# A change to a kernel

A Trainium2 kernel in Tile. Each change is traced through the code before it is run; then its result is given, and at the end why.

## The inputs

From the reference program:

~~~python
D_MODEL = 2048
BATCH = 1
SEQ = 256
DEPTH = 2
N_MIXERS = 2
N_RET_LAYERS = (DEPTH + 1) // 2
N_MLA_LAYERS = DEPTH // 2
EPS = 1e-6
ROPE_BASE = 10000.0
BLOCK = 128
RET_HEADS = 8
RET_DK = D_MODEL // RET_HEADS
RET_DV = 2 * RET_DK
RET_WIDTH = RET_HEADS * RET_DV
RET_QK = RET_HEADS * RET_DK
RET_IN = 2 * RET_QK + 2 * RET_WIDTH
MLA_HEADS = 16
MLA_NOPE = 128
MLA_ROPE = 64
MLA_V = 128
MLA_Q_RANK = 512
MLA_KV_RANK = 512
MLA_WIDTH = MLA_HEADS * MLA_V
MLA_IN = MLA_Q_RANK + MLA_KV_RANK + MLA_ROPE + MLA_WIDTH
DEPTH_2 = 1
HEAD_DIM = 64
A_HEADS = 8
A_WIDTH = A_HEADS * HEAD_DIM
CHUNK = 128
B_WIDTH = 768
CONV_WIDTH = 3
DILATION_PATTERNS = ((128, 1), (512, 4), (2048, 16))
C_HEADS_PER_PATTERN = 4
C_HEADS = C_HEADS_PER_PATTERN * len(DILATION_PATTERNS)
C_WIDTH = C_HEADS * HEAD_DIM
D_MIX = A_WIDTH + B_WIDTH + C_WIDTH
PROJ_SIZES = (A_WIDTH, A_WIDTH, B_WIDTH, B_WIDTH, B_WIDTH, C_WIDTH, C_WIDTH, C_WIDTH)
D_IN_PROJ = sum(PROJ_SIZES)
D_FF = 4 * D_MODEL
def setup_inputs(seed=0):
    out = dict(first_inputs(seed))
    for name, value in second_inputs(seed + 1).items():
        if name != "x":
            out[name + "_2"] = value
    return out
def setup_inputs(seed=0):
    import zlib
    import numpy as np
    out = dict(_drawn_inputs(seed))
    spreads = {}
    factors = {'ada_b': 4.454,
     'ret_gn_g': 4.329,
     'mla_q_norm_g': 8.0,
     'mla_kv_norm_g': 8.0,
     'attn_norm_2': 2.737,
     'q_norm_2': 41.705,
     'k_norm_2': 38.638,
     'mlp_norm_2': 11.439,
     'sgu_b_2': 4.865}
    for name, (base, spread) in spreads.items():
        noise = np.random.default_rng([zlib.crc32(name.encode()), seed]).standard_normal(out[name].shape)
        drawn = base * np.exp(spread * noise) if base else spread * noise
        out[name] = jnp.asarray(drawn.astype(out[name].dtype))
    for name, factor in factors.items():
        out[name] = (out[name] * factor).astype(out[name].dtype)
    return out
~~~

## The kernel

This version passes the check below. Parts that the changes do not touch are left out, as marked.

~~~python
import math
from collections import deque
from contextlib import ExitStack
import numpy as np
import concourse.bass as bass
import concourse.tile as tile
from concourse import mybir
from concourse._compat import with_exitstack
F32 = mybir.dt.float32
BF16 = mybir.dt.bfloat16
F32R = mybir.dt.float32r
I32 = mybir.dt.int32
AF = mybir.ActivationFunctionType
ALU = mybir.AluOpType
AX = mybir.AxisListType
FRAC = 0.9
RPOOL = 2
MPOOL = 1
QW = 3
LEAD = 6
ON_PE = (2, 5, 8, 11, 13, 15)
IDLE = 3
G_STEPS = [(2, 2)] * 6 + [(1, 2), (1, 4)]
GROUPS = [2] * 8
P = 128
D = 2048
S = 256
MT = 2
KT = D // P
EPS = 1e-6
NEG = -1e30
RH, RDK, RDV = 8, 256, 512
MH, NOPE, ROPE, MV = 16, 128, 64, 128
MLA_SCALE = (NOPE + ROPE) ** -0.5
CH, HD = 12, 64
DFF = 4 * D
TWO_PI = 2.0 * math.pi
MAGIC = 12582912.0
def _pi_parts():
    parts, rest = [], TWO_PI
    for _ in range(3):
        m, e = math.frexp(rest)
        p = math.floor(m * 256.0) / 256.0 * 2.0**e
        parts.append(p)
        rest -= p
    parts.append(float(np.float32(rest)))
    return parts
@with_exitstack
def tile_model(ctx: ExitStack, tc: tile.TileContext, A: dict, out: bass.AP):
    nc = tc.nc
    V, SC, G, PE, SY = nc.vector, nc.scalar, nc.gpsimd, nc.tensor, nc.sync
    const = ctx.enter_context(tc.tile_pool(name="const", bufs=1))
    raws = ctx.enter_context(tc.tile_pool(name="raws", bufs=6))
    wspl = ctx.enter_context(tc.tile_pool(name="wspl", bufs=3))
    heap = ctx.enter_context(tc.tile_pool(name="heap", bufs=10))
    xpool = ctx.enter_context(tc.tile_pool(name="xpool", bufs=4))
    work = ctx.enter_context(tc.tile_pool(name="work", bufs=1))
    small = ctx.enter_context(tc.tile_pool(name="small", bufs=1))
    psA = ctx.enter_context(tc.tile_pool(name="psA", bufs=1, space=bass.MemoryType.PSUM))
    psT = ctx.enter_context(tc.tile_pool(name="psT", bufs=2, space=bass.MemoryType.PSUM))
    acc_i = [0]
    def acc_tile(name, which=None):
        acc_i[0] = 1 - acc_i[0] if which is None else which
        return psA.tile([P, MT, 512], F32, name=name, tag=f"acc{acc_i[0]}")
    def tp_tile(name):
        return psT.tile([P, 512], F32, name=name, tag="tp")
    def mm_tile(name):
        return psT.tile([P, 512], F32, name=name, tag="mm")
    def heap_T(name):
        return heap.tile([P, 2, 4, S], F32R, name=name, tag="T")
    ident = const.tile([P, P], F32, name="ident")
    cst = work.tile([16, P], F32, name="cst", tag="sf", bufs=2)
    SY.dma_start(cst, A["c"].rearrange("o (r p) -> (o r) p", p=P))
    SC.dma_start(ident, A["k_ident"])
    x = [xpool.tile([P, MT, 512], F32, name=f"x{n}", tag="x") for n in range(4)]
    for n in range(4):
        SY.dma_start(x[n], A["x"][0, :, n * 512:(n + 1) * 512].rearrange("(m p) d -> p m d", p=P))
    st1 = work.tile([P, P], F32, name="st1", tag="v")
# ... lines 79 to 81 left out
    ones = const.tile([P, P], F32, name="ones")
    V.memset(ones, 1.0)
    mhalf = const.tile([P, 32], F32, name="mhalf")
    V.memset(mhalf, -0.5)
    cact = const.tile([P, KT], F32, name="cact")
# ... lines 87 to 89 left out
    cols1 = const.tile([P, 96], F32, name="cols1")
    tp = tp_tile("tp_cols")
    PE.transpose(tp[:, 0:96], st1[0:96], ident[0:96, 0:96])
    SC.activation(cols1, tp[:, 0:96], AF.Copy)
    ngc = [cols1[:, 0:16], cols1[:, 16:32]]
    shb = [cols1[:, 32:48], cols1[:, 64:80]]
    scb = [cols1[:, 48:64], cols1[:, 80:96]]
    def rstd_of(dst, total, scale):
        n = dst.shape[-1] if len(dst.shape) == 2 else None
        t = small.tile(list(total.shape), F32, name="rs_t", tag="rs_t", bufs=2)
        V.tensor_scalar(out=t, in0=total, scalar1=scale, scalar2=EPS, op0=ALU.mult, op1=ALU.add)
        m = mhalf[:, 0:n] if n is not None else mhalf[:, 0:total.shape[1] * total.shape[2]].rearrange(
            "p (a b) -> p a b", a=total.shape[1])
        G.tensor_tensor(out=dst, in0=t, in1=m, op=ALU.pow)
    uid = [0]
    def nm(s):
        uid[0] += 1
        return f"{s}_{uid[0]}"
    last_pe = [None]
    def in_order(ins):
        if last_pe[0] is not None:
            tc.add_manual_dep(ins.ins, last_pe[0].name,
                              mybir.DependencyInfo(mybir.DependencyClass.NoSync, mybir.DependencyReason.DATA),
                              reason="in_order")
        last_pe[0] = ins.ins
        return ins
    bg = deque()
    bg_due, bg_rate = [0.0], [0.0]
    def bg_step(n):
        bg_due[0] += n
        while bg_due[0] >= 1 and bg:
            bg_due[0] -= 1
            bg.popleft()()
        if not bg:
            bg_due[0] = 0.0
    def bg_all():
        while bg:
            bg.popleft()()
    lanes = {}
    lane_turn, ticks = [0], [0]
    def spawn(gen, lane="main", urgent=False, wait=1):
        q = lanes.setdefault(lane, deque())
        if urgent and q:
            q.insert(1, [gen, wait])
        else:
            q.append([gen, wait])
    def tick():
        ticks[0] += 1
        for q in lanes.values():
            if q:
                q[0][1] -= 1
        names = [n for n in lanes if lanes[n] and lanes[n][0][1] <= 0]
        if names:
            lane_turn[0] += 1
            q = lanes[names[lane_turn[0] % len(names)]]
            try:
                q[0][1] = next(q[0][0]) or 1
            except StopIteration:
                q.popleft()
                if q:
                    q[0][1] = min(q[0][1], 1)
        bg_step(bg_rate[0])
    def drain(lane="main"):
        q = lanes.get(lane, ())
        while q:
            for _ in q[0][0]:
                pass
            q.popleft()
    def split(dst, src, scale=None, n=None):
        hi, lo = dst[:, 0], dst[:, 1]
        if scale is None:
            SC.activation(hi, src, AF.Copy)
            V.tensor_tensor(out=lo, in0=src, in1=hi.bitcast(F32), op=ALU.subtract)
        else:
            SC.activation(hi, src, AF.Copy, scale=scale)
            V.scalar_tensor_tensor(out=lo, in0=src, scalar=scale, in1=hi.bitcast(F32),
                                   op0=ALU.mult, op1=ALU.subtract)
    def mm3(o, a, b, start, stop, order=True):
        ah, al = a
        bh, bl = b
        f = in_order if order else lambda i: i
        f(PE.matmul(o, ah, bh, start=start, stop=False))
        f(PE.matmul(o, ah, bl, start=False, stop=False))
        f(PE.matmul(o, al, bh, start=False, stop=stop))
    def gemm_steps(acc, lhs, pieces, kts, ncols, kstep=2, pool=0, order=True, lead=0, skew=0, half=None):
        if not isinstance(acc, list):
            acc = [acc[:, 0], acc[:, 1]]
        spans, i, nk = [], 0, len(kts)
        while i < nk:
            g = 1
            while g < kstep and i + g < nk and kts[i + g] == kts[i] + g:
                g += 1
            spans.append((i, g))
            i += g
        def weights(s):
            i, g = spans[s]
            raw = raws.tile([P, kstep, ncols], F32, name=nm("raw"), tag="raw")
# ... lines 187 to 192 left out
            ws = wspl.tile([P, 2, kstep, ncols], F32R, name=nm("ws"), tag="ws")
# ... lines 194 to 200 left out
        def block(s, ws, mts):
            i, g = spans[s]
            for j in range(g):
                t, q = lhs(kts[i + j])
                for mt in mts:
                    m = slice(mt * P, (mt + 1) * P)
                    mm3(acc[mt][:, :ncols], (t[:, 0, q, m], t[:, 1, q, m]), (ws[:, 0, j], ws[:, 1, j]),
                        i + j == 0, i + j == nk - 1, order=order)
# ... lines 209 to 228 left out
    def lhs_of(tiles):
        return lambda kt: (tiles[kt // 4], kt % 4)
    Acol = [const.tile([P, KT], F32, name=f"Acol{l}") for l in range(2)]
    Bcol = [const.tile([P, KT], F32, name=f"Bcol{l}") for l in range(2)]
    gate = {}
    def ada_items(src, shape, reduce, psum=False):
# ... lines 235 to 237 left out
        def view(ap):
            return ap.rearrange("p (a b) -> p a b", a=shape[0]) if len(shape) == 2 else ap
        def load(i):
            def f():
                if i == 0 and psum:
                    st["acc"] = mm_tile(nm("pacc"))[:, :size]
                elif i == 0:
                    st["acc"] = work.tile([P, 1024], F32, name=nm("aacc"), tag="aacc")[:, :size]
                raw = raws.tile([P, kk, size], F32, name=nm("araw"), tag="raw")
# ... lines 247 to 259 left out
    def mod_items(l, c0, ncols, psum=False):
        w = A["ada_w"][l][:, 0:2 * D].rearrange("k (s c) -> k s c", s=2)
        n = ncols // P
        def reduce(acc):
            if psum:
                sb = work.tile([P, 1024], F32, name=nm("aacc"), tag="aacc")[:, :2 * ncols]
# ... lines 266 to 272 left out
            t = small.tile([P, 4], F32, name=nm("sct"), tag="sct")
# ... lines 274 to 278 left out
    def gate_items(l, c0, ncols):
        w = A["ada_w"][l]
        def reduce(acc):
            for q in range(ncols // 512):
                b = 2 * D + c0 + q * 512
                t = work.tile([P, 512], F32, name=nm("gate"), tag="bc", bufs=4)
                SY.dma_start(t, A["ada_b"][l, b:b + 512].partition_broadcast(P))
                ps = tp_tile(nm("tp_gate"))
                (PE.matmul(ps, ones, acc[:, q * 512:(q + 1) * 512], start=True, stop=True))
                V.tensor_tensor(out=t, in0=ps, in1=t, op=ALU.add)
                gate[l, c0 // 512 + q] = t
        return ada_items(lambda r: w[r, 2 * D + c0:2 * D + c0 + ncols], (ncols,), reduce)
    def stat_tile(name):
        return small.tile([P, MT, 4], F32, name=nm(name), tag="stat", bufs=2)
    def add_stat(stt, n, src):
        for mt in range(MT):
            j = work.tile([P, 512], BF16, name=nm("junk"), tag="tmp")
            SC.activation(j, src[:, mt], AF.Square, accum_out=stt[:, mt, n:n + 1])
    def finish_rstd(stt, name):
        t = small.tile([P, MT], F32, name=nm("tot"), tag="tot", bufs=2)
        V.tensor_reduce(out=t, in_=stt, axis=AX.X, op=ALU.add)
        r = small.tile([P, MT], F32, name=nm(name), tag=name, bufs=1)
        rstd_of(r, t, 1.0 / D)
        return r
    def transpose_pair(src, blocks, name):
        ps = tp_tile(nm(name))
        for i, b in enumerate(blocks):
            for mt in range(MT):
                in_order(PE.transpose(ps[:, i * S + mt * P:i * S + (mt + 1) * P], src(b, mt), ident))
        return ps[:, :len(blocks) * S]
    def transposeT(src, nblk, name):
        for b0 in range(0, nblk, 2):
            bs = range(b0, min(b0 + 2, nblk))
            yield b0, len(bs), transpose_pair(src, bs, name)
    def flat(t):
        return t.rearrange("p h b s -> p h (b s)")
    def mod_hT(l, xs, r, kts, tiles, before=None):
        xn = {}
        for k0 in range(0, len(kts), 2):
            pair = kts[k0:k0 + 2]
            ps = tp_tile(nm("tp_h"))
            for b, kt in enumerate(pair):
                n, q = kt // 4, kt % 4
                if n not in xn:
                    cs = slice(q * P, min(4, q + len(kts) - k0 - b) * P)
                    xn[n] = work.tile([P, MT, 512], F32, name=nm("xn"), tag="rope" if n % 2 else "y")
# ... lines 325 to 332 left out
            for b, kt in enumerate(pair):
# ... lines 334 to 336 left out
                t = work.tile([P, 384], F32, name=nm("ht"), tag="sf", bufs=2)[:, :S]
# ... lines 338 to 340 left out
    def mod_hT_half(l, xs, r, kts, tiles, mt):
        for n in range(kts[0] // 4, kts[-1] // 4 + 1):
            ks = [k for k in kts if k // 4 == n]
            c0, c1 = ks[0] % 4 * P, (ks[-1] % 4 + 1) * P
            xn = work.tile([P, 512], F32, name=nm("xnh"), tag="rope" if n % 2 else "y")
# ... lines 346 to 351 left out
            for i, kt in enumerate(ks):
                t = work.tile([P, 384], F32, name=nm("hth"), tag="sf", bufs=2)[:, :P]
# ... lines 354 to 356 left out
    def scaled_T(xs, n, col):
        t = heap_T(nm("uT"))
        for b0, nb, ps in transposeT(lambda b, mt: xs[n][:, mt, b * P:(b + 1) * P], 4, "tp_u"):
            for b in range(nb):
                q = b0 + b
                split(t[:, :, q], ps[:, b * S:(b + 1) * S], scale=col[:, n * 4 + q:n * 4 + q + 1])
        return t
# ... lines 364 to 368 left out
    QK = RH * RDK
    def ret_pieces(h, which):
        if which == "qk":
            return [(w_in, h * RDK, (h + 1) * RDK), (w_in, QK + h * RDK, QK + (h + 1) * RDK)]
        b = 2 * QK + (RH * RDV if which == "g" else 0)
        return [(w_in, b + h * RDV, b + (h + 1) * RDV)]
    cols2 = const.tile([P, 116], F32, name="cols2")
    gnc, mgc = cols2[:, 0:32], cols2[:, 64:80]
    fag = const.tile([P, KT], F32, name="fag")
    cosT = const.tile([P, MT, P], F32, name="cosT")
    sinT = const.tile([P, MT, P], F32, name="sinT")
    def late_vectors():
        st2 = work.tile([P, P], F32, name="st2", tag="v")
# ... lines 382 to 395 left out
        V.tensor_tensor(out=fag, in0=cols2[:, 32:48], in1=cols2[:, 48:64], op=ALU.mult)
        freq = work.tile([P, P], F32, name="freq", tag="qkT")
        SY.dma_start(freq, A["k_freq"].partition_broadcast(P))
        posi = const.tile([P, MT], I32, name="posi")
        for mt in range(MT):
            SY.dma_start(posi[:, mt:mt + 1],
                         A["positions"][:, mt * P:(mt + 1) * P].rearrange("o p -> p o"))
        posf = const.tile([P, MT], F32, name="posf")
        V.tensor_copy(posf, posi)
        ang = work.tile([P, MT, P], F32, name="ang", tag="g", bufs=2)
        rn = work.tile([P, MT, P], F32, name="rn", tag="rope")
        for mt in range(MT):
            V.tensor_scalar(out=ang[:, mt], in0=freq, scalar1=posf[:, mt:mt + 1], scalar2=None, op0=ALU.mult)
        V.tensor_scalar(out=rn, in0=ang, scalar1=1.0 / TWO_PI, scalar2=MAGIC, op0=ALU.mult, op1=ALU.add)
        V.tensor_scalar(out=rn, in0=rn, scalar1=MAGIC, scalar2=None, op0=ALU.subtract)
        for p_ in _pi_parts():
            V.scalar_tensor_tensor(out=ang, in0=rn, scalar=-p_, in1=ang, op0=ALU.mult, op1=ALU.add)
        V.tensor_scalar(out=ang, in0=ang, scalar1=3.1415925, scalar2=-3.1415925, op0=ALU.min, op1=ALU.max)
        SC.activation(sinT, ang, AF.Sin)
        V.tensor_scalar(out=rn, in0=ang, scalar1=-1.0, scalar2=None, op0=ALU.mult)
        V.tensor_tensor(out=rn, in0=rn, in1=ang, op=ALU.max)
        V.tensor_scalar(out=rn, in0=rn, scalar1=-1.0, scalar2=math.pi / 2, op0=ALU.mult, op1=ALU.add)
# ... lines 418 to 421 left out
    def ret_front(h, src):
        dec = work.tile([P, S], F32, name=nm("dec"), tag="D", bufs=3)
        SY.dma_start(dec, A["k_decay"][h])
        ro = work.tile([P, MT, 512], F32, name=nm("rope"), tag="rope")
        for mt in range(MT):
            t = work.tile([P, 512], F32, name=nm("rt"), tag="tmp")
# ... lines 428 to 438 left out
        qk = work.tile([P, 2, 4, S], F32R, name=nm("qkT"), tag="qkT")
        for b0, n, ps in transposeT(lambda b, mt: ro[:, mt, b * P:(b + 1) * P], 4, "tp_qk"):
            split(flat(qk[:, :, b0:b0 + 2]), ps)
        yield 2
        ps = mm_tile(nm("ps_s"))
# ... lines 444 to 446 left out
        for j in range(2):
            mm3(ps[:, 256:384], kk(j, 1), (qk[:, 0, j, P:S], qk[:, 1, j, P:S]), j == 0, j == 1)
        sf = work.tile([P, 384], F32, name=nm("sf"), tag="sf", bufs=2)
        V.tensor_tensor(out=sf[:, 0:S], in0=ps[:, 0:S], in1=dec, op=ALU.mult)
        V.tensor_tensor(out=sf[:, S:384], in0=ps[:, S:384], in1=dec[:, 0:P], op=ALU.mult)
        ss = work.tile([P, 2, 384], F32R, name=nm("ss"), tag="ss", bufs=2)
        split(ss, sf)
        st_h[h] = ss
    def ret_gate(src):
        g = work.tile([P, MT, 512], F32, name=nm("sg"), tag="g", bufs=2)
        SC.activation(g, src, AF.Silu)
        return g
    def ret_back(h, vsrc, g):
        v = work.tile([P, 2, MT, 512], F32R, name=nm("v"), tag="v")
        split(v, vsrc)
        if not hasattr(g, "shape"):
            g = g()
        yield 1
        ss = st_h.pop(h)
        y = work.tile([P, MT, 512], F32, name=nm("yret"), tag="y")
        for n in range(MT):
            ps = mm_tile(nm("ps_y"))
            if n == 0:
                mm3(ps, (ss[:, 0, 0:P], ss[:, 1, 0:P]), (v[:, 0, 0], v[:, 1, 0]), True, True)
            else:
                mm3(ps, (ss[:, 0, P:S], ss[:, 1, P:S]), (v[:, 0, 0], v[:, 1, 0]), True, False)
                mm3(ps, (ss[:, 0, S:384], ss[:, 1, S:384]), (v[:, 0, 1], v[:, 1, 1]), False, True)
            bs = small.tile([P, 6], F32, name=nm("bs"), tag="bs")
            V.bn_stats(bs, ps)
            mv = small.tile([P, 2], F32, name=nm("mv"), tag="mv")
            V.bn_aggr(mv, bs)
            rs = small.tile([P, 1], F32, name=nm("rs"), tag="rs")
            rstd_of(rs, mv[:, 1:2], 1.0)
            V.scalar_tensor_tensor(out=y[:, n], in0=ps, scalar=mv[:, 0:1], in1=g[:, n],
                                   op0=ALU.subtract, op1=ALU.mult)
            SC.activation(y[:, n], y[:, n], AF.Copy, scale=rs)
        yield 3
        while h == 6 and not heap_free:
            yield 1
        t = heap_T(nm("yT"))
        for b0, nb, ps in transposeT(lambda b, mt: y[:, mt, b * P:(b + 1) * P], 4, "tp_y"):
            for b in range(nb):
                q = b0 + b
                split(t[:, :, q], ps[:, b * S:(b + 1) * S], scale=gnc[:, h * 4 + q:h * 4 + q + 1])
        yT[h] = t
    hT = {}
# ... lines 493 to 496 left out
    NPH = 4
    part_chunks = [(h, w) for h in range(NPH) for w in ("qk", "v", "g")]
    part = {}
    def group_items(kts, psum=True):
        items, c0, n = [], kts[0] * P, len(kts) * P
        while n:
            m = n if n <= 512 else 256
            items += mod_items(0, c0, m, psum=psum)
            c0, n = c0 + m, n - m
        return items
    def first_mods(n, on_pe):
        w = A["ada_w"][0][:, 0:2 * D].rearrange("k (s c) -> k s c", s=2)
        acc = work.tile([P, 1024], F32, name="aacc0", tag="aacc")[:, :2 * n * P]
        ps = tp_tile("tp_ada0")
        row, first = 1, True
        kk = 1024 // (2 * n * P)
        for i in range(KT // kk):
            raw = raws.tile([P, kk, 2 * n * P], F32, name=nm("araw"), tag="raw")
# ... lines 515 to 517 left out
            for j in range(kk):
                kt = i * kk + j
                if kt in on_pe:
                    for q in range(2 * n):
                        in_order(PE.matmul(ps[:, row * 2 * n + q:row * 2 * n + q + 1], raw[:, j, q * P:(q + 1) * P],
                                           cact[:, kt:kt + 1], start=True, stop=True))
                    row += 1
                elif first:
# ... lines 526 to 530 left out
        def finish():
            for q in range(2 * n):
                in_order(PE.matmul(ps[:, q:q + 1], acc[:, q * P:(q + 1) * P], ones[:, 0:1], start=True, stop=True))
            t = small.tile([P, 4], F32, name="sct0", tag="sct")[:, :2 * n]
            V.tensor_reduce(out=t, in_=ps[:, :row * 2 * n].rearrange("p (r q) -> p q r", q=2 * n), axis=AX.X, op=ALU.add)
            V.tensor_tensor(out=Bcol[0][:, :n], in0=t[:, :n], in1=shb[0][:, :n], op=ALU.add)
            V.tensor_tensor(out=t[:, n:], in0=t[:, n:], in1=scb[0][:, :n], op=ALU.add)
            V.scalar_tensor_tensor(out=Acol[0][:, :n], in0=t[:, n:], scalar=1.0, in1=ngc[0][:, :n],
                                   op0=ALU.add, op1=ALU.mult)
        return finish
    mod_hT(0, x, r0, groups[0], hT, before=first_mods(len(groups[0]), ON_PE))
    for gi, kts in enumerate(groups):
# ... lines 543 to 551 left out
        for ci, cw in enumerate(part_chunks):
# ... lines 553 to 557 left out
            if gi == 0:
                if ci % 2 == 0:
                    pt = heap.tile([P, 2, MT, 512], F32, name=nm("part"), tag="T")
# ... lines 561 to 573 left out
    def run(gen):
        for _ in gen:
            tick()
    def proj(pieces, tiles, ncols=512, kts=None, pool=0, which=None):
        acc = acc_tile(nm("acc"), which)
        run(gemm_steps(acc, lhs_of(tiles), pieces, kts or list(range(KT)), ncols, pool=pool))
        return acc
    def out_chunk(w, tiles, n, kts, g=None, pool=0, which=None):
        acc = proj([(w, n * 512, (n + 1) * 512)], tiles, kts=kts, pool=pool, which=which)
        if g is None:
            V.tensor_tensor(out=x[n], in0=acc, in1=x[n], op=ALU.add)
        else:
            for mt in range(MT):
                V.tensor_tensor(out=acc[:, mt], in0=acc[:, mt], in1=g, op=ALU.mult)
                V.tensor_tensor(out=x[n][:, mt], in0=acc[:, mt], in1=x[n][:, mt], op=ALU.add)
# ... lines 589 to 592 left out
    def part_tail(h):
        spawn(ret_front(h, part[h, "qk"]))
        spawn(ret_back(h, part[h, "v"], lambda: ret_gate(part[h, "g"])))
    OTHERS = {4: (1, 2), 5: (3,), 6: (), 7: ()}
    def ret_head(h):
        o = OTHERS[h]
        if len(o) > 0:
            part_tail(o[0])
        acc = proj(ret_pieces(h, "qk"), hT, pool=RPOOL)
        spawn(ret_front(h, acc), urgent=True)
        if len(o) > 1:
            part_tail(o[1])
        g = ret_gate(proj(ret_pieces(h, "g"), hT, pool=RPOOL))
        acc = proj(ret_pieces(h, "v"), hT, pool=RPOOL)
        spawn(ret_back(h, acc, g), urgent=True)
# ... lines 608 to 623 left out
    r1 = small.tile([P, MT], F32, name="r1", tag="r1", bufs=1)
    hT = {}
    def last_rows(mt):
        a = accs[mt]
        V.tensor_tensor(out=a, in0=a, in1=gate[0, 3], op=ALU.mult)
        V.tensor_tensor(out=x[3][:, mt], in0=a, in1=x[3][:, mt], op=ALU.add)
        j = work.tile([P, 512], BF16, name=nm("junk"), tag="tmp")
        SC.activation(j, x[3][:, mt], AF.Square, accum_out=st1_[:, mt, 3:4])
        t = small.tile([P, 1], F32, name=nm("tot"), tag="rs")
        V.tensor_reduce(out=t, in_=st1_[:, mt], axis=AX.X, op=ALU.add)
        rstd_of(r1[:, mt:mt + 1], t, 1.0 / D)
# ... lines 635 to 646 left out
    def hT_tail():
        for kt in range(LEAD, KT, 2):
            mod_hT(1, x, r1, [kt, kt + 1], hT)
            yield 1
    spawn(hT_tail(), wait=0)
    for c0 in range(0, D, 1024):
        bg.extend(gate_items(1, c0, 1024))
# ... lines 654 to 656 left out
    cmask = work.tile([P, S], F32, name="cmask", tag="D", bufs=3)
    SY.dma_start(cmask, A["k_mask"][3])
    cT = {}
    def latent_tail(i, acc, gcol):
        stt = small.tile([P, MT], F32, name=nm("lst"), tag="lst")
        for mt in range(MT):
            j = work.tile([P, 512], BF16, name=nm("junk"), tag="tmp")
            SC.activation(j, acc[:, mt], AF.Square, accum_out=stt[:, mt:mt + 1])
        rs = small.tile([P, MT], F32, name=nm("lrs"), tag="lrs")
        rstd_of(rs, stt, 1.0 / 512)
        cn = work.tile([P, MT, 512], F32, name=nm("cn"), tag="y")
        for mt in range(MT):
            SC.activation(cn[:, mt], acc[:, mt], AF.Copy, scale=rs[:, mt:mt + 1])
        yield 2
        t = heap_T(nm("cT"))
        for b0, nb, ps in transposeT(lambda b, mt: cn[:, mt, b * P:(b + 1) * P], 4, "tp_c"):
            for b in range(nb):
                q = b0 + b
                split(t[:, :, q], ps[:, b * S:(b + 1) * S], scale=gcol[:, q:q + 1])
        cT[i] = {0: t}
    cos32 = [cosT[:, mt].rearrange("p (j q) -> p j q", q=4)[:, :, 0] for mt in range(MT)]
    sin32 = [sinT[:, mt].rearrange("p (j q) -> p j q", q=4)[:, :, 0] for mt in range(MT)]
    def rope_small(dst, src, mt, nh):
        t = work.tile([P, 2, 2, 32], F32, name=nm("rs_"), tag="tmp")
        t = t[:, :nh]
        s4 = src.rearrange("p a (b f) -> p a b f", b=2)
        d4 = dst.rearrange("p a (b f) -> p a b f", b=2)
        for b in range(2):
            V.tensor_tensor(out=d4[:, :, b], in0=s4[:, :, b],
                            in1=cos32[mt].unsqueeze(1).to_broadcast([P, nh, 32]), op=ALU.mult)
            V.tensor_tensor(out=t[:, :, b], in0=s4[:, :, 1 - b],
                            in1=sin32[mt].unsqueeze(1).to_broadcast([P, nh, 32]), op=ALU.mult)
        for b in range(2):
            V.tensor_tensor(out=d4[:, :, b], in0=d4[:, :, b], in1=t[:, :, b], op=ALU.add if b else ALU.subtract)
    def softmax_rows(ps, mask, segs, scale, pr, m_all, m_out, den_out):
        for i, (a, b) in enumerate(segs):
            V.tensor_tensor_reduce(out=pr[:, a:b], in0=ps[:, a:b], in1=mask[:, S - (b - a):S], scale=1.0, scalar=-3.0e38,
                                   op0=ALU.add, op1=ALU.max, accum_out=m_out[i])
        nb = small.tile([P, 2], F32, name=nm("nb"), tag="nb", bufs=2)
        V.tensor_scalar(out=nb, in0=m_all, scalar1=-scale, scalar2=None, op0=ALU.mult)
        for i, (a, b) in enumerate(segs):
            SC.activation(pr[:, a:b], pr[:, a:b], AF.Exp, scale=scale, bias=nb[:, i:i + 1], accum_out=den_out[i])
    def probs_T(pr):
        ps = tp_tile(nm("tp_p"))
        for i in range(3):
            in_order(PE.transpose(ps[:, i * P:(i + 1) * P], pr[:, i * P:(i + 1) * P], ident))
        ss = work.tile([P, 2, 384], F32R, name=nm("pT"), tag="ss", bufs=2)
        split(ss, ps[:, :384])
        return ss
    def attn_v(o, n, ss, v0, v1):
        if n == 0:
            mm3(o, (ss[:, 0, 0:P], ss[:, 1, 0:P]), v0, True, True)
        else:
            mm3(o, (ss[:, 0, P:S], ss[:, 1, P:S]), v0, True, False)
            mm3(o, (ss[:, 0, S:384], ss[:, 1, S:384]), v1, False, True)
    SEG = [(0, P), (P, 384)]
    yT = {}
    gs = {}
    krT = [work.tile([P, S], F32R, name=f"krT{i}", tag="D", bufs=3) for i in range(2)]
    G_HEADS = [3, 4, 4, 3, 2]
    def g_steps(i):
        h0, n = sum(G_HEADS[:i]), G_HEADS[i] * MV
        k = ROPE if i == 0 else 0
        c0 = 1088 + h0 * MV - k
        acc = [mm_tile(nm("accg")) for _ in range(MT)] if i == 0 else acc_tile(nm("accg"), 0)
        steps = KT // 2
        for st in gemm_steps(acc, lhs_of(hT), [(w_in, c0, c0 + k + n)], list(range(KT)), k + n, pool=MPOOL):
            steps -= 1
            if steps == 0:
                g_evac(i, acc, k, n, h0)
            yield 1
    def g_evac(i, acc, k, n, h0):
        g = work.tile([P, MT, 512], F32, name=nm("mg"), tag="g", bufs=2)
        if isinstance(acc, list):
            for mt in range(MT):
                SC.activation(g[:, mt, :n], acc[mt][:, k:k + n], AF.Silu)
        else:
            SC.activation(g[:, :, :n], acc[:, :, k:k + n], AF.Silu)
        if k:
            kr = work.tile([P, MT, P], F32, name="kr", tag="rope")
            for mt in range(MT):
                rope_small(kr[:, mt, 0:ROPE].unsqueeze(1), acc[mt][:, 0:ROPE].unsqueeze(1), mt, 1)
                V.tensor_copy(kr[:, mt, ROPE:P], kr[:, mt, 0:ROPE])
            def kr_tail():
                ps = transpose_pair(lambda b, mt: kr[:, mt], [0], "tp_kr")
                SC.activation(krT[0], ps, AF.Copy)
                V.tensor_tensor(out=krT[1], in0=ps, in1=krT[0].bitcast(F32), op=ALU.subtract)
                return
                yield
            spawn(kr_tail(), wait=4)
        for h in range(G_HEADS[i]):
            gs[h0 + h] = g[:, :, h * MV:(h + 1) * MV]
    qTs, kvs = {}, {}
    def q_evac(p, acc):
        qs = work.tile([P, MT, 384], F32, name=nm("qs"), tag="rope")
        for mt in range(MT):
            a3 = acc[:, mt, 0:384].rearrange("p (h d) -> p h d", h=2)
            SC.activation(qs[:, mt, 0:256].rearrange("p (h d) -> p h d", h=2), a3[:, :, 0:NOPE], AF.Copy)
        for mt in range(MT):
            a3 = acc[:, mt, 0:384].rearrange("p (h d) -> p h d", h=2)
            rope_small(qs[:, mt, 256:384].rearrange("p (h d) -> p h d", h=2), a3[:, :, NOPE:192], mt, 2)
        def tail():
            qT = qTs[p] = work.tile([P, 2, 3, S], F32R, name=nm("qT"), tag="qkT")
            for b0, nb, ps in transposeT(lambda b, mt: qs[:, mt, b * P:(b + 1) * P], 3, "tp_q"):
                split(flat(qT[:, :, b0:b0 + nb]), ps)
            return
            yield
        spawn(tail(), lane="q", wait=QW)
    def kv_evac(p, acc):
        a4 = acc.rearrange("p m (h e d) -> p m h e d", h=2, e=2)
        ks = work.tile([P, MT, 2, P], F32, name=nm("ks"), tag="tmp")
        kv = kvs[p] = work.tile([P, 2, 4, S], F32R, name=nm("kv"), tag="v")
        for mt in range(MT):
            SC.activation(ks[:, mt], a4[:, mt, :, 0], AF.Copy)
        for mt in range(MT):
            split(kv[:, :, 2 + mt].rearrange("p s (h d) -> p s h d", h=2), a4[:, mt, :, 1])
        def tail():
            ps = transpose_pair(lambda b, mt: ks[:, mt, b], range(2), "tp_k")
            split(flat(kv[:, :, 0:2]), ps)
            issued[p] = ticks[0]
            return
            yield
        spawn(tail(), lane="q", wait=1)
        spawn(mla_tail(p), wait=2)
    issued = {}
    def mla_tail(p):
        while p not in issued or ticks[0] < issued[p] + 2:
            yield 1
        kv = kvs.pop(p)
        qT = qTs.pop(p)
        rden = small.tile([P, 4], F32, name=nm("rden"), tag="rden", bufs=2)
        den = small.tile([P, 4], F32, name=nm("den"), tag="den", bufs=2)
        mx = small.tile([P, 4], F32, name=nm("mx"), tag="mx", bufs=2)
        prs = []
        for hh in range(2):
            rb = slice(hh * ROPE, (hh + 1) * ROPE)
            ps = mm_tile(nm("ps_sc"))
            for n, (a, b) in enumerate(SEG):
                w = b - a
                t = slice(n * P, (n + 1) * P)
                mm3(ps[:, a:b], (qT[:, 0, hh, t], qT[:, 1, hh, t]), (kv[:, 0, hh, :w], kv[:, 1, hh, :w]), True, False)
                mm3(ps[:, a:b], (qT[rb, 0, 2, t], qT[rb, 1, 2, t]), (krT[0][rb, :w], krT[1][rb, :w]), False, True)
            pr = work.tile([P, 384], F32, name=nm("pr"), tag="sf", bufs=2)
            ix = [2 * hh, 2 * hh + 1]
            softmax_rows(ps, cmask, SEG, MLA_SCALE, pr, mx[:, 2 * hh:2 * hh + 2],
                         [mx[:, i:i + 1] for i in ix], [den[:, i:i + 1] for i in ix])
            prs.append(pr)
        yield 2
        sss = [probs_T(pr) for pr in prs]
        yield 2
        o_ps = mm_tile(nm("ps_o"))
        for hh in range(2):
            vh = lambda m: (kv[:, 0, 2 + m, hh * P:(hh + 1) * P], kv[:, 1, 2 + m, hh * P:(hh + 1) * P])
            for n in range(MT):
                attn_v(o_ps[:, (n * 2 + hh) * P:(n * 2 + hh + 1) * P], n, sss[hh], vh(0), vh(1))
        V.reciprocal(rden, den)
        og = work.tile([P, MT, 2, P], F32, name=nm("og"), tag="y")
        for n in range(MT):
            for hh in range(2):
                V.scalar_tensor_tensor(out=og[:, n, hh], in0=o_ps[:, (n * 2 + hh) * P:(n * 2 + hh + 1) * P],
                                       scalar=rden[:, 2 * hh + n:2 * hh + n + 1], in1=gs[2 * p + hh][:, n],
                                       op0=ALU.mult, op1=ALU.mult)
        yield 2
        if p % 2 == 0:
            yT[p // 2] = heap_T(nm("yT1"))
        t = yT[p // 2]
        ps = transpose_pair(lambda b, mt: og[:, mt, b], range(2), "tp_o")
        q0 = 2 * (p % 2)
        split(flat(t[:, :, q0:q0 + 2]), ps)
    run(cq_steps)
    spawn(latent_tail(0, acc, cols2[:, 108:112]))
    spawn(latent_tail(1, proj([(w_in, 512, 1024)], hT, which=1, pool=MPOOL), cols2[:, 112:116]))
    run(g_steps(0))
    def all_gates():
        for i in range(1, len(G_HEADS)):
            yield from g_steps(i)
    gates = all_gates()
    def some_gates(n):
        for _ in range(n):
            if next(gates, 0) == 0:
                return
            tick()
    for p in range(MH // 2):
        n0, n1 = G_STEPS[p]
        acc = acc_tile(nm("accq"), 1)
        run(gemm_steps(acc, lhs_of(cT[0]), [(w_uq, p * 384, (p + 1) * 384)], list(range(4)), 384))
        q_evac(p, acc)
        some_gates(n0)
        acc = acc_tile(nm("acckv"), 1)
        run(gemm_steps(acc, lhs_of(cT[1]), [(w_ukv, p * 512, (p + 1) * 512)], list(range(4)), 512))
        kv_evac(p, acc)
        some_gates(n1)
    run(gates)
    bg_all()
# ... lines 851 to 854 left out
    for n in range(4):
# ... lines 856 to 858 left out
        fg = work.tile([P, 512], F32, name=nm("fgb"), tag="bc", bufs=4)
# ... lines 860 to 862 left out
        t = work.tile([P, MT, 512], F32, name=nm("xf"), tag="y")
        V.tensor_tensor(out=t, in0=x[n], in1=fg.unsqueeze(1).to_broadcast([P, MT, 512]), op=ALU.mult)
        add_stat(sf2, n, t)
        def u_tail(n=n):
            uT[n] = scaled_T(x, n, fag)
            return
            yield
        spawn(u_tail(), wait=2)
    r1 = finish_rstd(st2_, "r1")
    tot = small.tile([P, MT], F32, name="totf", tag="tot", bufs=2)
    V.tensor_reduce(out=tot, in_=sf2, axis=AX.X, op=ALU.add)
    V.tensor_tensor(out=tot, in0=tot, in1=r1, op=ALU.mult)
    V.tensor_tensor(out=tot, in0=tot, in1=r1, op=ALU.mult)
    r2 = small.tile([P, MT], F32, name="r2", tag="r2", bufs=1)
    rstd_of(r2, tot, 1.0 / D)
    rr = small.tile([P, MT], F32, name="rr", tag="rr", bufs=1)
    V.tensor_tensor(out=rr, in0=r1, in1=r2, op=ALU.mult)
    def rows_scaled(dst, acc, ncols, func=AF.Copy, r=rr):
        for mt in range(MT):
            SC.activation(dst[:, mt], acc[:, mt, :ncols], func, scale=r[:, mt:mt + 1])
    w_in = A["w_in_2"][0]
    O_U, O_V, O_B, O_C, O_X, O_Q, O_K, O_VC = 0, 512, 1024, 1792, 2560, 3328, 4096, 4864
    masks = []
    for i in range(3):
        m_ = work.tile([P, S], F32, name=f"mask{i}", tag="D", bufs=3)
        G.dma_start(m_, A["k_mask"][i])
        masks.append(m_)
    CSC = HD ** -0.5
    cm = small.tile([P, MT, CH], F32, name="cm", tag="cm", bufs=1)
    cden = small.tile([P, MT, CH], F32, name="cden", tag="cden", bufs=1)
    co = heap.tile([P, MT, CH, HD], F32, name="co", tag="T")
    cq, ck, cv_ = {}, {}, {}
    def norm_tail(acc, gcol, dst):
        qs = work.tile([P, MT, 384], F32, name=nm("qs2"), tag="rope")
        rows_scaled(qs, acc, 384)
        sq = work.tile([P, MT, 384], F32, name=nm("sq2"), tag="y")
        V.tensor_tensor(out=sq, in0=qs, in1=qs, op=ALU.mult)
        sm = small.tile([P, 12], F32, name=nm("sm"), tag="sm")
        V.tensor_reduce(out=sm, in_=sq.rearrange("p m (h d) -> p (m h) d", d=HD), axis=AX.X, op=ALU.add)
        rs = small.tile([P, 12], F32, name=nm("rs2"), tag="rs2")
        rstd_of(rs, sm, 1.0 / HD)
        q3 = qs.rearrange("p m (h d) -> p (m h) d", d=HD)
        V.tensor_tensor(out=q3, in0=q3, in1=rs.unsqueeze(2).to_broadcast([P, 12, HD]), op=ALU.mult)
        yield 3
        for b0, nb, ps in transposeT(lambda b, mt: qs[:, mt, b * P:(b + 1) * P], 3, "tp_q2"):
            split(flat(dst[:, :, b0:b0 + nb]), ps, scale=gcol)
    def c_pair(half, b):
        qT, kT, vv = cq[half], ck[half], cv_[half]
        prs = []
        for i in range(2):
# ... lines 913 to 919 left out
            pr = work.tile([P, 384], F32, name=nm("pr2"), tag="sf", bufs=2)
# ... lines 921 to 924 left out
        sss = [probs_T(pr) for pr in prs]
        yield 2
        o_ps = mm_tile(nm("ps_o2"))
# ... lines 928 to 933 left out
        h0 = half * 6 + 2 * b
        SC.activation(co[:, :, h0:h0 + 2], o4, AF.Copy)
    yT = {}
    def mixture():
        mM = small.tile([P, MT, 4], F32, name="mM", tag="mM", bufs=1)
        V.tensor_tensor(out=mM, in0=cm[:, :, 0:4], in1=cm[:, :, 4:8], op=ALU.max)
        V.tensor_tensor(out=mM, in0=mM, in1=cm[:, :, 8:12], op=ALU.max)
        ce = small.tile([P, MT, CH], F32, name="ce", tag="ce", bufs=1)
        for p_ in range(3):
            V.tensor_tensor(out=ce[:, :, 4 * p_:4 * p_ + 4], in0=cm[:, :, 4 * p_:4 * p_ + 4], in1=mM, op=ALU.subtract)
        SC.activation(ce, ce, AF.Exp, scale=CSC)
        ct = small.tile([P, MT, CH], F32, name="ct", tag="ct", bufs=1)
        V.tensor_tensor(out=ct, in0=ce, in1=cden, op=ALU.mult)
        V.tensor_tensor(out=mM, in0=ct[:, :, 0:4], in1=ct[:, :, 4:8], op=ALU.add)
        V.tensor_tensor(out=mM, in0=mM, in1=ct[:, :, 8:12], op=ALU.add)
# ... lines 949 to 952 left out
        V.tensor_tensor(out=co3, in0=co3,
                        in1=ce.rearrange("p m h -> p (m h)").unsqueeze(2).to_broadcast([P, MT * CH, HD]), op=ALU.mult)
# ... lines 955 to 963 left out
    def sgu_weights():
        sg = work.tile([P, 8, P], F32, name="sg", tag="y")
        G.dma_start(sg, A["sgu_w_2"][0].rearrange("h i j -> i h j"))
        tri = work.tile([P, P], F32, name="tri", tag="sf", bufs=2)
        G.dma_start(tri, A["k_tri"])
        yield 3
        sgf = work.tile([P, 8, P], F32, name="sgf", tag="rope")
# ... lines 971 to 977 left out
        sgT[0] = work.tile([P, 2, 8, P], F32R, name="sgT", tag="qkT")
        split(sgT[0], sgf)
    def sgu_mix(av, au):
        t = sgT[0]
        ya = work.tile([P, MT, 512], F32, name="ya", tag="y")
# ... lines 983 to 996 left out
        for b0, nb, ps in transposeT(lambda b, mt: ya[:, mt, b * P:(b + 1) * P], 4, "tp_ya"):
            split(flat(yT[0][:, :, b0:b0 + 2]), ps)
    cvs = {}
    def conv_tail(half, acc, cs_):
        z = work.tile([P, MT, 384], F32, name=nm("z"), tag="rope")
        for mt in range(MT):
# ... lines 1003 to 1005 left out
        zT = work.tile([P, 3, S + 2], F32, name=nm("zT"), tag="v")
        V.memset(zT[:, :, 0:2], 0.0)
        for b0, nb, ps in transposeT(lambda b, mt: z[:, mt, b * P:(b + 1) * P], 3, "tp_z"):
            SC.activation(zT[:, b0:b0 + nb, 2:S + 2], ps.rearrange("p (b s) -> p b s", s=S), AF.Copy)
        yield 1
        cv = cvs[half] = work.tile([P, 3, S], F32, name=nm("cv"), tag="qkT")
# ... lines 1012 to 1018 left out
    def conv_gate(half, acc):
        bs_ = work.tile([P, MT, 384], F32, name=nm("bsc"), tag="y")
        rows_scaled(bs_, acc, 384)
        yield 1
        cv = cvs[half]
        for b0, nb, ps in transposeT(lambda b, mt: bs_[:, mt, b * P:(b + 1) * P], 3, "tp_b"):
            V.tensor_tensor(out=cv[:, b0:b0 + nb], in0=ps.rearrange("p (b s) -> p b s", s=S),
                            in1=cv[:, b0:b0 + nb], op=ALU.mult)
        for b in range(3):
            kt = 4 + half * 3 + b
            split(yT[kt // 4][:, :, kt % 4], cv[:, b])
    def residual():
        for n in range(4):
            for mt in range(MT):
                V.scalar_tensor_tensor(out=x[n][:, mt], in0=x[n][:, mt], scalar=r1[:, mt:mt + 1], in1=fgb[n],
                                       op0=ALU.mult, op1=ALU.mult)
            yield 1
    def heads_of(half, o, tag, gcol, store):
        c0 = o + half * 384
        acc = proj([(w_in, c0, c0 + 384)], uT, ncols=384)
        if half == 0:
            store[half] = work.tile([P, 2, 3, S], F32R, name=nm("qT2"), tag=tag)
        else:
            store[half] = heap.tile([P, 2, 3, S], F32R, name=nm("qT2"), tag="T")
        spawn(norm_tail(acc, gcol, store[half]), lane="n")
    for half in range(2):
# ... lines 1045 to 1048 left out
        vv = cv_[half] = heap.tile([P, 2, MT, 384], F32R, name=nm("vv"), tag="T")
        for mt in range(MT):
            split(vv[:, :, mt], acc[:, mt, :384], scale=rr[:, mt:mt + 1])
        for b in range(3):
            spawn(c_pair(half, b), wait=2 if half == 0 and b == 0 else 1)
    spawn(mixture())
    spawn(residual())
    spawn(sgu_weights(), lane="n")
    acc = proj([(w_in, O_V, O_V + 512)], uT)
    av = work.tile([P, 2, MT, 512], F32R, name="av", tag="v")
    for mt in range(MT):
        split(av[:, :, mt], acc[:, mt], scale=rr[:, mt:mt + 1])
    acc = proj([(w_in, O_U, O_U + 512)], uT)
    au = work.tile([P, MT, 512], F32, name="au", tag="g", bufs=2)
    rows_scaled(au, acc, 512)
    spawn(sgu_mix(av, au), lane="n")
    for half in range(2):
        c0 = half * 384
        cs_ = work.tile([P, MT, 384], F32, name=nm("cs"), tag="g", bufs=2)
# ... lines 1068 to 1071 left out
        spawn(conv_tail(half, acc, cs_), lane="n")
        acc = proj([(w_in, O_B + c0, O_B + c0 + 384)], uT, ncols=384)
        spawn(conv_gate(half, acc), lane="n")
# ... lines 1075 to 1078 left out
    def u4_tail(n):
        uT4[n] = scaled_T(x, n, mgc)
        return
        yield
    for n in range(4):
        out_chunk(A["w_out_2"][0], yT, n, korder)
        add_stat(st4, n, x[n])
        spawn(u4_tail(n), wait=2)
    r4 = finish_rstd(st4, "r4")
    w1, w2 = A["w_mlp_in_2"][0], A["w_mlp_out_2"][0]
    NG = 8
    aT = {}
    def relu_tail(key, acc):
        a = work.tile([P, MT, 512], F32, name=nm("relu"), tag="y")
        rows_scaled(a, acc, 512, func=AF.Relu, r=r4)
        SC.activation(a, a, AF.Square)
        yield 2
        t = aT[key] = heap_T(nm("aT"))
        for b0, nb, ps in transposeT(lambda b, mt: a[:, mt, b * P:(b + 1) * P], 4, "tp_a"):
            split(flat(t[:, :, b0:b0 + 2]), ps)
    def mlp_in(gidx):
        for c in range(2):
            col = gidx * 1024 + c * 512
            spawn(relu_tail((gidx, c), proj([(w1, col, col + 512)], uT4)))
    def mlp_out(gidx):
        w = w2[gidx * 1024:(gidx + 1) * 1024]
        tiles = {c: aT[gidx, c] for c in range(2)}
# ... lines 1106 to 1115 left out
            def rows_out(mt):
                V.tensor_tensor(out=x[n][:, mt], in0=accs[mt], in1=x[n][:, mt], op=ALU.add)
                SY.dma_start(out[0, mt * P:(mt + 1) * P, c], x[n][:, mt])
# ... lines 1119 to 1126 left out
_INS = ["x", "c", "positions", "ada_w", "ada_b", "norm_g", "ret_w_in", "ret_gn_g", "ret_w_out", "mla_w_in",
# ... lines 1128 to 1142 left out
        same = (a - b) % (dil or 1) == 0
# ... lines 1144 to 1152 left out
def kernel(**inputs):
# ... lines 1154 to 1159 left out
    for name, a in given.items():
        arrays[f"in_{name}_dram"] = a
        aps[name] = nc.dram_tensor(f"in_{name}_dram", a.shape, mybir.dt.from_np(a.dtype), kind="ExternalInput").ap()
    o = nc.dram_tensor("out_0_dram", (1, S, D), F32, kind="ExternalOutput").ap()
# ... lines 1164 to 1168 left out
~~~

## The check

Each version is built for the chip and then run in the instruction-level simulator with its race detector on. The run must end, and the outputs must be finite and agree with the reference within bounds. A version can fail by a data race, a semaphore race, a deadlock, NaN or inf, wrong values, a read of memory that it has not written, or a refusal by the build. The simulator fills memory that was never written with NaN and refuses most reads of bytes that still belong to an earlier tile. Tile gives a tile its slot at its first write; tiles of one tag take their slots in the order in which the code first writes them, while other ready work may be reordered; a deadlock over slots is found when the kernel is built.

## Change 1, to the kernel above

~~~diff
--- before.py
+++ after.py
@@ -17,10 +17,11 @@
 RPOOL = 2
 MPOOL = 1
 QW = 3
+TPW, PVW = 2, 2
 LEAD = 6
 ON_PE = (2, 5, 8, 11, 13, 15)
 IDLE = 3
-G_STEPS = [(2, 2)] * 6 + [(1, 2), (1, 4)]
+G_STEPS = [(2, 3)] * 3 + [(2, 2), (2, 2), (2, 1), (1, 1), (1, 3)]
 GROUPS = [2] * 8
 P = 128
 D = 2048
@@ -726,7 +727,7 @@
                 g_evac(i, acc, k, n, h0)
             yield 1
     def g_evac(i, acc, k, n, h0):
-        g = work.tile([P, MT, 512], F32, name=nm("mg"), tag="g", bufs=2)
+        g = work.tile([P, MT, 512], F32, name=nm("mg"), tag="y")
         if isinstance(acc, list):
             for mt in range(MT):
                 SC.activation(g[:, mt, :n], acc[mt][:, k:k + n], AF.Silu)
@@ -737,15 +738,18 @@
             for mt in range(MT):
                 rope_small(kr[:, mt, 0:ROPE].unsqueeze(1), acc[mt][:, 0:ROPE].unsqueeze(1), mt, 1)
                 V.tensor_copy(kr[:, mt, ROPE:P], kr[:, mt, 0:ROPE])
-            def kr_tail():
+        def tail():
+            gT = work.tile([P, 4, S], F32, name=nm("gT"), tag="g", bufs=2)
+            for b0, nb, ps in transposeT(lambda b, mt: g[:, mt, b * P:(b + 1) * P], G_HEADS[i], "tp_g"):
+                SC.activation(gT[:, b0:b0 + nb].rearrange("p b s -> p (b s)"), ps, AF.Copy)
+                for b in range(b0, b0 + nb):
+                    gs[h0 + b] = gT[:, b]
+                yield 1
+            if k:
                 ps = transpose_pair(lambda b, mt: kr[:, mt], [0], "tp_kr")
                 SC.activation(krT[0], ps, AF.Copy)
                 V.tensor_tensor(out=krT[1], in0=ps, in1=krT[0].bitcast(F32), op=ALU.subtract)
-                return
-                yield
-            spawn(kr_tail(), wait=4)
-        for h in range(G_HEADS[i]):
-            gs[h0 + h] = g[:, :, h * MV:(h + 1) * MV]
+        spawn(tail(), lane="g", wait=2)
     qTs, kvs = {}, {}
     def q_evac(p, acc):
         qs = work.tile([P, MT, 384], F32, name=nm("qs"), tag="rope")
@@ -801,28 +805,29 @@
             softmax_rows(ps, cmask, SEG, MLA_SCALE, pr, mx[:, 2 * hh:2 * hh + 2],
                          [mx[:, i:i + 1] for i in ix], [den[:, i:i + 1] for i in ix])
             prs.append(pr)
-        yield 2
+        V.reciprocal(rden, den)
+        for hh in range(2):
+            for n, (a, b) in enumerate(SEG):
+                SC.activation(prs[hh][:, a:b], prs[hh][:, a:b], AF.Copy, scale=rden[:, 2 * hh + n:2 * hh + n + 1])
+        yield TPW
         sss = [probs_T(pr) for pr in prs]
-        yield 2
-        o_ps = mm_tile(nm("ps_o"))
+        while 2 * p + 1 not in gs:
+            yield 1
+        yield PVW
+        o = mm_tile(nm("ps_o"))
         for hh in range(2):
+            ss, c = sss[hh], hh * S
             vh = lambda m: (kv[:, 0, 2 + m, hh * P:(hh + 1) * P], kv[:, 1, 2 + m, hh * P:(hh + 1) * P])
-            for n in range(MT):
-                attn_v(o_ps[:, (n * 2 + hh) * P:(n * 2 + hh + 1) * P], n, sss[hh], vh(0), vh(1))
-        V.reciprocal(rden, den)
-        og = work.tile([P, MT, 2, P], F32, name=nm("og"), tag="y")
-        for n in range(MT):
-            for hh in range(2):
-                V.scalar_tensor_tensor(out=og[:, n, hh], in0=o_ps[:, (n * 2 + hh) * P:(n * 2 + hh + 1) * P],
-                                       scalar=rden[:, 2 * hh + n:2 * hh + n + 1], in1=gs[2 * p + hh][:, n],
-                                       op0=ALU.mult, op1=ALU.mult)
-        yield 2
+            mm3(o[:, c:c + S], vh(0), (ss[:, 0, 0:S], ss[:, 1, 0:S]), True, False)
+            mm3(o[:, c + P:c + S], vh(1), (ss[:, 0, S:384], ss[:, 1, S:384]), False, True)
+        for hh in range(2):
+            oh = o[:, hh * S:(hh + 1) * S]
+            V.tensor_tensor(out=oh, in0=oh, in1=gs[2 * p + hh], op=ALU.mult)
         if p % 2 == 0:
             yT[p // 2] = heap_T(nm("yT1"))
         t = yT[p // 2]
-        ps = transpose_pair(lambda b, mt: og[:, mt, b], range(2), "tp_o")
         q0 = 2 * (p % 2)
-        split(flat(t[:, :, q0:q0 + 2]), ps)
+        split(flat(t[:, :, q0:q0 + 2]), o)
     run(cq_steps)
     spawn(latent_tail(0, acc, cols2[:, 108:112]))
     spawn(latent_tail(1, proj([(w_in, 512, 1024)], hT, which=1, pool=MPOOL), cols2[:, 112:116]))
~~~

### Trace

1. Hunks in order.
- Constants: `TPW, PVW = 2, 2`; new `G_STEPS`, from (2,3) three times down to (1,1), (1,3).
- `g_evac`: `g` moves from tag "g" (2 slots) to "y" (1 slot).
- New `tail()` in lane "g", wait 2: transposes `g` through "tp" into `gT` (tag "g", 2 slots), fills `gs` with [128,256] views, and does the old `kr_tail` at the end for i=0.
- `mla_tail`: `V.reciprocal(rden, den)` moves up; `pr` is scaled by `rden`; a `while 2 * p + 1 not in gs` spin is added; o is computed transposed in one "mm" bank, gated in PSUM, and split into `yT`. `og` and its transposes go.

2. Are the numbers right? `probs_T` gives blocks (q0,k0), (q1,k0), (q1,k1). `mm3(o[:, c:c + S], vh(0), ...ss[:, 0, 0:S]...)` gives dv × 256 queries from keys 0..127, and the second call adds keys 128..255 to columns c+128..c+255. Row n of `pr` is scaled by `rden[:, 2hh+n]`, the former factor. Column hh·256+n·128 matches the removed `tp_o` layout. Values close.

3. Do the accumulation bits hold? The Trainium skill's PSUM page says that a first matmul clears the bits of the whole bank on its quadrants. For hh=1 the clear comes after hh=0's six matmuls, because `mm3` goes through `in_order`, so hh=0 is complete. Columns 0..127 never receive a stop flag, which that page says has no effect on hardware.

4. Is the gate operand legal? `V.tensor_tensor(out=oh, in0=oh, in1=gs[2 * p + hh], ...)` has one PSUM input, one SBUF input and an fp32 PSUM output. Legal. `gT` is written for b0..b0+nb before `gs` names it: 3 heads give 512 then 256 columns. Closed.

5. Do "y" and "rope" order well? `cn` of both latents is used up by tick 3 of `g_steps(0)`, before `g_evac(0)`. `kr` is transposed on the fourth tick after the evacuation, as with the old `wait=4`. Closed.

6. What about the one-slot tag "v" of `kv`? `kv(p+1)` gets its slot only after the PV matmuls of pair p, its last readers. Until then the split in `kv_evac(p+1)` cannot finish, so `acckv` keeps "acc1". Then `acc_tile(nm("accq"), 1)` of pair p+2 cannot be written. Its matmuls are chained by `in_order`. So if the code emits `uq(p+2)` before PV(p), PE waits on acc1, acc1 on kv, and kv on a PE instruction behind it. Does the tick schedule keep PV(p) ahead?

7. Ticks. The inside of `gemm_steps` is partly left out; `steps = KT // 2`, with `g_evac` at the eighth yield, and the 32 counts summed in `G_STEPS` fix one yield per two k tiles, after their matmuls. So uq and ukv take 2 ticks each. Let T1 be the tick after `g_evac(0)`. Then kv_evac(0) follows T7, kv(1) T16, kv(2) T25, kv(3) T34, kv(4) T42, kv(5) T50, kv(6) T56. Gate evacuations precede T17, T31, T47 and T65. uq(6) is first emitted before T52, uq(7) before T58. Hence PV(4) must be emitted by T51 and PV(5) by T57. From `kv_evac` an undisturbed tail takes +1 for K, +3 scores, +5 probabilities, +7 PV; for pair 5 that is exactly T57, with no slack. The old list left nine ticks there (2+2+1+2+2).

8. First and middle trips. One lane runs per tick, from [main, g, q], by `lane_turn[0] % len(names)`.
- Pair 0: K T8, scores T10, probabilities T12, PV T14. Clean.
- Pair 1 with g(1): PV at T23 or T24, either parity. Clean.
- Pair 2: probabilities at T30. At T32 main and g are ready; both parities at T18 lead to an even `lane_turn` at T32, so main runs PV(2); Q3 T33, g(2) T34.
- Pair 3: K T35, an empty main turn T36, g T37, scores T38, g ends T39, probabilities T40, Q4 T41, PV(3) T42. Clean.
- Pair 4: K T43, scores T45, probabilities T47, g(3) first block T48. `lane_turn` is odd there.

9. At T49 main (PV4), g and q (Q5) are all ready, so the choice is `lane_turn` mod 3. Earlier lines that set that residue are left out, so all three are run.
- Index 0: PV4 T49, Q5 T50, g T51; T52 has three ready and index 0, so mla(5) finds 5 not in `issued` and yields; g ends T53; K5 T54. `ticks[0] < issued[p] + 2` puts scores at T56 or later, so PV(5) at T60 or later.
- Index 1: g T49, Q5 T50, PV4 T51, g ends T52, empty main turn T53, K5 T54, empty turn T55, Q6 T56, scores T57; PV(5) at T61 or later.
- Index 2: Q5 T49, then main and g with an odd turn: g T50; T51 three ready, index 1, g ends. PV(4) is still not emitted when uq(6) is emitted before T52.

10. Follow the first two branches. After T56 `kv_evac(6)` needs the "v" slot of `kv(5)`, whose last reads are PV(5), emitted at T60 or later. Before T58 uq(7) asks for "acc1", held by `acckv(6)`, which is read by `split(kv[:, :, 2 + mt]...)`. PV(5) follows uq(7) in the PE chain by `tc.add_manual_dep`. The cycle is shut: uq(7) → split of kv(6) → PV(5) → uq(7). In the third branch the same holds with uq(6), kv(5) and PV(4). Can reordering help? The NoSync edges fix PE order, and "v" and "acc1" each have a single slot, so no ready work breaks the loop.

11. Could the removed output section compensate? It stood after PV in the old tail, so its loss only lets the next tail start sooner; K5, sharing turns with lane "g", is what arrives late.

12. Among the remaining places, `gT(2)` reuses the slot of `gT(0)` after PV(1) (T24 at the latest, against T34), and `gT(3)` that of `gT(1)` after PV(3) (T42, against T48). Both close. Arithmetic and operands also close.

13. Weighing: the only fault found is the slot cycle among "v", "acc1" and the PE order, reached in all three residues of `lane_turn`. The remaining doubt is the hidden body of `gemm_steps`. The forecast is a deadlock, found when the kernel is built.

Verdict before the run: it deadlocks (chance of passing: 17 in 100).

### Result

The version deadlocked.

~~~text
DeadlockException: Deadlock detected!
Tile fgb_1627_9946 (needed by I-9947, InstDMACopy from kernel.py::865) is waiting for a slot of tag 'bc' of pool 'work' (bufs=4); all of that tag's slots are held by gate_1285_7884, gate_1287_7889, gate_1492_9105, gate_1494_9110.
Tile mask0_10490 (needed by I-10491, InstDMACopy from kernel.py::893) is waiting for a slot of tag 'D' of pool 'work' (bufs=3); all of that tag's slots are held by cmask_6914, krT0_6916, krT1_6917.
Tile kv_1506_9168 (needed by I-9171, InstActivation from kernel.py::162) is waiting for a slot of tag 'v' of pool 'work' (bufs=1); all of that tag's slots are held by kv_1457_8895.
Tile accq_1509_9193 (needed by I-9199, InstMatmult from kernel.py::172) is waiting for a slot of tag 'acc1' of pool 'psA' (bufs=1); all of that tag's slots are held by acckv_1496_9115.
Tile ws_1533_9339 (needed by I-9340, InstActivation from kernel.py::162) is waiting for a slot of tag 'ws' of pool 'wspl' (bufs=3); all of that tag's slots are held by ws_1511_9196, ws_1514_9220, ws_1521_9272.
Tile raw_1560_9519 (needed by I-9520, InstDMACopy from kernel.py::190) is waiting for a slot of tag 'raw' of pool 'raws' (bufs=6); all of that tag's slots are held by raw_1532_9337, raw_1534_9354, raw_1542_9393, raw_1548_9425, raw_1551_9459, raw_1557_9500.
If the tiles on a line above must be live at the same time, raise bufs= for their tag or give some of them another tag.
  line 1169, in kernel: with tile.TileContext(nc) as tc:
~~~

## Trying a fix

Steps 6 and 10 found this loop. In the message, `accq_1509` waits for "acc1" held by `acckv_1496`, and `kv_1506` waits for "v" held by `kv_1457`. The raw, ws, "bc" and "D" lines are likely followers. A repair can emit PV(p-2) before uq(p), whatever the lane rotation.

~~~diff
--- before.py
+++ after.py
@@ -784,4 +784,5 @@
         spawn(mla_tail(p), wait=2)
     issued = {}
+    pv_out = set()
     def mla_tail(p):
         while p not in issued or ticks[0] < issued[p] + 2:
@@ -821,4 +822,5 @@
             mm3(o[:, c:c + S], vh(0), (ss[:, 0, 0:S], ss[:, 1, 0:S]), True, False)
             mm3(o[:, c + P:c + S], vh(1), (ss[:, 0, S:384], ss[:, 1, S:384]), False, True)
+        pv_out.add(p)
         for hh in range(2):
             oh = o[:, hh * S:(hh + 1) * S]
@@ -844,4 +846,6 @@
     for p in range(MH // 2):
         n0, n1 = G_STEPS[p]
+        while p > 1 and p - 2 not in pv_out:
+            tick()
         acc = acc_tile(nm("accq"), 1)
         run(gemm_steps(acc, lhs_of(cT[0]), [(w_uq, p * 384, (p + 1) * 384)], list(range(4)), 384))
~~~

Before uq(p), ticks run until PV(p-2) is in the PE order, so "v" and then "acc1" can free. The gates that PV(4) and PV(5) need are evacuated earlier, so the loop ends. In the residues traced, K may precede PV but takes one of two "tp" slots, and no "tp" user comes between Q6 and scores(5). Left-out code after the loop and numerics that the deadlock hid remain the risk. Chance of passing: 82 in 100.

The patched version passed the check.

The run confirms that with PV(p-2) emitted before uq(p) the build finds an order and the check passes, though not on a chip. The fault is cured; what is given up is emitting projection matmuls while a late PV waits. The forecast's 'no "tp" user comes between Q6 and scores(5)' guesses at left-out `bg` rates, since `tp_gate` also uses "tp". That pair's order is still left to lane turns.

## Why change 1 failed

The rule that decides the case: a producer placed in the forced PE order must come after the last reader whose release it needs, when that reader is itself placed in that order. The edges come from `in_order`, and "v" and "acc1" have one slot each, so the scheduler cannot reorder around them. Before the change, ten ticks stood between `kv_evac(4)` and uq(6) and nine between `kv_evac(5)` and uq(7), and no lane "g" took turns, so PV was emitted first.

On a chip. The build stops while the instructions are being ordered, so no program exists and nothing reaches a chip.

The trace in hindsight. The forecast was right. Step 6 holds and names the cycle. The message likely settles the residue that step 9 left open as index 2, with PV(4) emitted after uq(6); step 10's last case is then the reported one. Its fuller argument about PV(5), and step 11's naming of K5 as what arrives late, belong to the other branches. Recounted, the new `G_STEPS` sums to 32. Pair 5 has seven ticks from `kv_evac(5)` to uq(7), against nine in the old list, while pair 4 has nine from `kv_evac(4)` to uq(6), against ten, which is too few in the branch of index 2, where lanes "g" and "q" take the turns at T49 to T51. Step 7's yield count rests partly on left-out lines of `gemm_steps`. The patched version keeps the change's tick lists and adds ticks only where PV(p-2) is late, so it does not depend on the residue for this cycle.

To carry over. When a change adds a lane or shortens the gaps between stages scheduled by ticks, count the ticks until the last reader of each one-slot tile is emitted. Compare that with the next producer in the forced engine order, including the turns that other lanes take.
